# A change to a kernel

A Trainium2 kernel in Tile. Each change is traced through the code before it is run; then its result is given, and at the end why.

## The inputs

From the reference program:

~~~python
D_MODEL = 1024
BATCH = 1
SEQ = 512
DEPTH = 1
PLE_DIM = 256
ROPE_THETA = 500000.0
EPS = 1e-6
NEG_INF = -1e30
MIX_WIDTH = D_MODEL
MLA_V_DIM = 64
MLA_NOPE_DIM = 64
MLA_ROPE_DIM = 32
MLA_QK_DIM = MLA_NOPE_DIM + MLA_ROPE_DIM
MLA_WIDTH = MIX_WIDTH // 2
MLA_HEADS = MLA_WIDTH // MLA_V_DIM
MLA_Q_RANK = 3 * D_MODEL // 8
MLA_KV_RANK = 4 * MLA_V_DIM
Q_BLOCK = 128
DIL_HEAD_DIM = 64
DIL_WIDTH = MIX_WIDTH - MLA_WIDTH
DIL_HEADS = DIL_WIDTH // DIL_HEAD_DIM
DIL_ROT_DIM = DIL_HEAD_DIM // 4
DIL_PATTERNS = ((128, 1), (512, 4), (2048, 16))
IN_SPLITS = (MLA_Q_RANK, MLA_KV_RANK, MLA_ROPE_DIM, DIL_WIDTH, DIL_WIDTH, DIL_WIDTH)
IN_WIDTH = sum(IN_SPLITS)
PEER_KEYS = 128
PEER_EXPERTS = PEER_KEYS * PEER_KEYS
PEER_HEADS = 8
PEER_QDIM = 128
PEER_HALF = PEER_QDIM // 2
PEER_TOPK = 16
PEER_CHUNK = 128
kernel_name = "hybrid_mla_dilswa_peer_encoder"
_first_inputs = setup_inputs
_narrow_inputs = setup_inputs
~~~

The reference program's inputs, by name, type and shape:

~~~text
x: float32 [1, 512, 1024]
p: float32 [1, 1, 512, 256]
g_mix: float32 [1, 1024]
w_in: float32 [1, 1024, 2208]
g_cq: float32 [1, 384]
w_uq: float32 [1, 384, 768]
g_ckv: float32 [1, 256]
w_ukv: float32 [1, 256, 1024]
g_out_mla: float32 [1, 512]
g_out_dil: float32 [1, 512]
w_out: float32 [1, 1024, 1024]
g_ffn: float32 [1, 1024]
w_peer_q: float32 [1, 1024, 1024]
peer_keys1: float32 [1, 128, 64]
peer_keys2: float32 [1, 128, 64]
peer_u: float32 [1, 16384, 1024]
peer_v: float32 [1, 16384, 1024]
g_ple: float32 [1, 1024]
w_ple_gate: float32 [1, 1024, 1024]
w_ple_proj: float32 [1, 256, 1024]
g_final: float32 [1024]
~~~

## The kernel

This version passes the check below. Parts that the changes do not touch are left out, as marked.

~~~python
import math
from contextlib import ExitStack
import numpy as np
import concourse.bass as bass
import concourse.tile as tile
from concourse import mybir
from concourse.masks import make_identity
from concourse._compat import with_exitstack
F32 = mybir.dt.float32
I32 = mybir.dt.int32
U32 = mybir.dt.uint32
BF = mybir.dt.bfloat16
HF = mybir.dt.float16
FR = mybir.dt.float32r
AF = mybir.ActivationFunctionType
OP = mybir.AluOpType
AX = mybir.AxisListType
P = 128
T = 512
D = 1024
NT = T // P
NC = D // P
EPS = 1e-6
CQ, CKV, KR = 384, 256, 32
NH = 8
HD = 64
QK = 96
MLA_SCALE = QK ** -0.5
DIL_SCALE = HD ** -0.5
K = 16
NK = 128
HK = NH * K
NEG = -3.0e38
G_MIX, G_CQ, G_CKV, G_OUT, G_PLE, G_FFN = 0, 8, 11, 13, 21, 29
G_COLS = 37
GATHER = 0
DENSE = [1, 2, 3]
ORDER = [1, 2, 3, 0]
LATE = DENSE.index(ORDER[2])
TD = len(DENSE) * P
CH = 32
GI = 4
GS = 32768.0
ROWS = 8
SCB = 3
IDB = 1
WQB = 4
PRB = 6
UB = 3
VB = 3
KE = 12
END = 10
NE, NX = 2, 4
FILL_A, FILL_B, FILL_D = 0.8, 3, 2
FILL_E = 2.2
PRE = ("gates", ORDER[2], 0)
ED = 2, 1, 0, 0
HB, AB, GY = 2, 2, 1.6
GL = 1
GW = 8
EH = 16
@with_exitstack
def encoder_kernel(ctx, tc, x, xT, pT, w_in, w_uq, w_ukv, w_out, w_pq, keysT, u, v, uT, vB, w_gate, w_proj,
                   gcols, g_ffn, g_final, bias, rope_m, rope_d, out):
    nc = tc.nc
    tok = [slice(t * P, (t + 1) * P) for t in range(NT)]
    perm = ctx.enter_context(tc.tile_pool(name="perm", bufs=1))
    att_s = ExitStack()
    att = att_s.enter_context(tc.tile_pool(name="att", bufs=1, side="right"))
    wk_s = ExitStack()
    wk = wk_s.enter_context(tc.tile_pool(name="wk", bufs=2))
    pj_s = ExitStack()
    pj = pj_s.enter_context(tc.tile_pool(name="pj", bufs=3))
    ps1_s = ExitStack()
    ps1 = ps1_s.enter_context(tc.tile_pool(name="ps1", bufs=2, space=bass.MemoryType.PSUM))
    def t4(shape, name):
        return wk.tile(shape, F32, tag="t4", name=name, bufs=3)
    def t2(shape, name):
        return wk.tile(shape, F32, tag="t2", name=name, bufs=6)
    gc = perm.tile([P, G_COLS], F32, name="gc")
    nc.sync.dma_start(gc, gcols)
    nTh = pj.tile([P, NC, T], FR, name="nTh", bufs=1)
    nTl = pj.tile([P, NC, T], FR, name="nTl", bufs=1)
    WCOLS = {"kv": (CQ, CQ + CKV + KR), "kd": (1184, 1696), "cq": (0, CQ), "qd": (672, 1184), "vd": (1696, 2208)}
    raw = {}
    def load_piece(name, c):
        c0, c1 = WCOLS[name]
        w = pj.tile([P, 512], F32, tag="w", name="w", bufs=3)[:, :c1 - c0]
        nc.sync.dma_start(w, w_in[c * P:(c + 1) * P, c0:c1])
        raw[name, c] = w
    def norm_chunk(c):
        xc = t2([P, T], "xc")
        nc.sync.dma_start(xc, xT[c * P:(c + 1) * P, :])
        g = gc[:, G_MIX + c:G_MIX + c + 1]
        nc.scalar.activation(nTh[:, c, :], xc, AF.Copy, scale=g)
        nc.vector.scalar_tensor_tensor(nTl[:, c, :], xc, g, nTh[:, c, :].bitcast(F32), op0=OP.mult, op1=OP.subtract)
    ident = perm.tile([P, P], F32, name="ident")
    make_identity(nc, ident)
    nhalf = perm.tile([P, 1], F32, name="nhalf")
    nc.gpsimd.memset(nhalf, -0.5)
    io = wk.tile([P, NK], F32, name="io")
    nc.gpsimd.iota(io, pattern=[[1, NK]], base=0, channel_multiplier=0, allow_small_or_imprecise_dtypes=True)
    iob = perm.tile([P, NK], BF, name="iob")
    nc.gpsimd.tensor_copy(iob, io)
    kbd = perm.tile([P, 2, NK], F32, name="kbd")
    nc.gpsimd.memset(kbd, 0.0)
    r1 = perm.tile([P, NT], F32, name="r1")
    eis = [perm.tile([P, HK // 2], I32, name=f"ei{s}") for s in range(2)]
    gts = perm.tile([P, NH, K], F32, name="gts")
    hh = perm.tile([P, HK], F32, name="hh")
# ... lines 111 to 113 left out
    ones = att.tile([P, 1], F32, name="ones")
    nc.gpsimd.memset(ones, 1.0)
    kkT = att.tile([P, NH, T], F32, name="kkT")
    vv = att.tile([P, 2, NT, NH * HD], F32, name="vv")
    kd = att.tile([P, 4, T], F32, name="kd")
    qT = att.tile([P, NH, T], F32, name="qT")
    qd = att.tile([P, 4, T], F32, name="qd")
    def rstd_of(sq, small, src, width, pre=None):
        ss = small.tile([P, 3], F32, tag="ss", name="ss", bufs=8)
        nc.scalar.activation(sq, src, AF.Square, accum_out=ss[:, 0:1], scale=1.0 if pre is None else pre)
        nc.vector.tensor_scalar(ss[:, 1:2], ss[:, 0:1], 1.0 / width, EPS, op0=OP.mult, op1=OP.add)
        nc.gpsimd.tensor_tensor(ss[:, 2:3], ss[:, 1:2], nhalf, op=OP.pow)
        return ss[:, 2:3]
    def junk(width):
        return t2([P, 512], "sq").bitcast(BF)[:, :width]
    def tp1():
        return ps1.tile([P, 4, P], F32, tag="tp", name="tp", bufs=4)
    def mm1():
        return ps1.tile([P, 512], F32, tag="mm", name="mm", bufs=4)
    def proj(ps, lhs, rhs, n):
        for c in range(n):
            nc.tensor.matmul(ps, lhs[:, c, :], rhs[:, c, :], start=(c == 0), stop=(c == n - 1))
    def mul_g(dst, ps, g0, m):
        nc.vector.tensor_mul(dst, ps, gc[:, g0:g0 + m][:, :, None].to_broadcast([P, m, P]))
    def load_w(pool, src, c0, c1, eng, tag, bufs):
        kc = src.shape[0] // P
        w = pool.tile([P, kc, c1 - c0], F32, tag=tag, name="w", bufs=bufs)
        eng.dma_start(w, src[:, c0:c1].rearrange("(c p) n -> p c n", p=P))
        return w
    def row_bc(g, row):
        nc.sync.dma_start(g, bass.AP(tensor=row.tensor, offset=row.offset, ap=[[0, P], [1, D]]))
        return g
    def rope(view, tab, nh, half):
        ab = t2([P, 2, nh, 2 * half], "ab")
        a, b = ab[:, 0], ab[:, 1]
        cos = tab[:, 0, :][:, None, :].to_broadcast([P, nh, 2 * half])
        sin = tab[:, 1, :]
        nc.vector.tensor_mul(a, view, cos)
        nc.vector.tensor_mul(b[:, :, :half], view[:, :, half:],
                             sin[:, :half][:, None, :].to_broadcast([P, nh, half]))
        nc.vector.tensor_mul(b[:, :, half:], view[:, :, :half],
                             sin[:, half:][:, None, :].to_broadcast([P, nh, half]))
        nc.vector.tensor_add(view, a, b)
    def w_step(name, c):
        w = raw.pop((name, c))
        n = w.shape[1]
        wh = pj.tile([P, 512], FR, tag="wh", name="wh", bufs=2)[:, :n]
        nc.scalar.activation(wh, w, AF.Copy)
        wl = pj.tile([P, 512], FR, tag="wl", name="wl", bufs=2)[:, :n]
        nc.vector.tensor_sub(wl, w, wh.bitcast(F32))
        return wh, wl
    def mm_step(c, acc, wh, wl):
        for t in range(NT):
            for k, (l, r) in enumerate(((nTl, wh), (nTh, wl), (nTh, wh))):
                nc.tensor.matmul(acc[t], l[:, c, tok[t]], r, start=(c == 0 and k == 0),
                                 stop=(c == NC - 1 and k == 2))
    ckT = pj.tile([P, 2, T], F32, name="ckT", bufs=1)
    krT = pj.tile([KR, T], F32, name="krT", bufs=1)
    cqT = pj.tile([P, 3, T], F32, name="cqT", bufs=1)
    W = {}
    def post_latent(src, n, g0, dst, kr):
        lat = []
        for t in range(NT):
            c = src[t]
            r = rstd_of(junk(n * P), wk, c[:, :n * P], n * P)
            nc.vector.tensor_scalar(c[:, :n * P], c[:, :n * P], r, None, op0=OP.mult)
            if kr:
                rope(c[:, n * P:][:, None, :], rm[:, t], 1, 16)
        yield
        for t in range(NT):
            ps = tp1()
            for k in range(n):
                nc.tensor.transpose(ps[:, k, :], src[t][:, k * P:(k + 1) * P], ident)
            if kr:
                nc.tensor.transpose(ps[:KR, n, :], src[t][:, n * P:n * P + KR], ident)
            mul_g(dst[:, :, tok[t]], ps[:, :n, :], g0, n)
            if kr:
                nc.scalar.activation(krT[:, tok[t]], ps[:KR, n, :], AF.Copy)
            if t % 2:
                yield
        if kr:
            for h in range(NH):
                if h % 2:
                    nc.scalar.activation(kkT[HD:QK, h, :], krT, AF.Copy)
                else:
                    nc.vector.tensor_copy(kkT[HD:QK, h, :], krT)
            yield
            for hp in range(NH // 2):
                ps = tp1().rearrange("p a b -> p (a b)")
                for c in range(2):
                    nc.tensor.matmul(ps, W["ukv"][:, c, hp * P:(hp + 1) * P], ckT[:, c, :], start=(c == 0), stop=(c == 1))
                for a in range(2):
                    nc.scalar.activation(kkT[:HD, 2 * hp + a, :], ps[a * HD:(a + 1) * HD, :], AF.Copy)
                if hp % 2:
                    yield
            for t in range(NT):
                ps = tp1().rearrange("p a b -> p (a b)")
                for c in range(2):
                    nc.tensor.matmul(ps, ckT[:, c, tok[t]], W["ukv"][:, c, 512:], start=(c == 0), stop=(c == 1))
                nc.scalar.activation(vv[:, 0, t, :], ps, AF.Copy)
                if t % 2:
                    yield
        else:
            for t in range(NT):
                qt = t4([P, NH, QK], "qt")
                for s in range(2):
                    ps = tp1().rearrange("p a b -> p (a b)")
                    for c in range(3):
                        nc.tensor.matmul(ps[:, :384], cqT[:, c, tok[t]], W["uq"][:, c, s * 384:(s + 1) * 384],
                                         start=(c == 0), stop=(c == 2))
                    nc.scalar.activation(qt[:, 4 * s:4 * s + 4, :].rearrange("p h d -> p (h d)"), ps[:, :4 * QK],
                                         AF.Copy, scale=MLA_SCALE)
                rope(qt[:, :, HD:], rm[:, t], NH, 16)
                yield
                for s in range(2):
                    ps = tp1()
                    for h in range(4):
                        nc.tensor.transpose(ps[:QK, h, :], qt[:, 4 * s + h, :], ident)
                    nc.scalar.activation(qT[:QK, 4 * s:4 * s + 4, tok[t]], ps[:QK], AF.Copy)
    def post_dil(src, dst):
        for t in range(NT):
            rope(src[t].rearrange("p (h d) -> p h d", h=NH)[:, :, :16], rd[:, t], NH, 8)
            if t % 2:
                yield
        for t in range(NT):
            ps = tp1()
            for c in range(4):
                nc.tensor.transpose(ps[:, c, :], src[t][:, c * P:(c + 1) * P], ident)
            nc.scalar.activation(dst[:, :, tok[t]], ps, AF.Copy)
            if t % 2:
                yield
    seq = [(n, c) for n in ("kv", "kd", "cq", "qd", "vd") for c in range(NC)]
    pos_ = [0]
    def prefetch(k):
        for _ in range(k):
            if pos_[0] < len(seq):
                load_piece(*seq[pos_[0]])
                pos_[0] += 1
# ... lines 252 to 255 left out
    rm = pj.tile([P, NT, 2, 32], F32, name="rm", bufs=1)
    rd = pj.tile([P, NT, 2, 16], F32, name="rd", bufs=1)
    def misc_loads():
        nc.sync.dma_start(rm, rope_m.rearrange("(t p) a r -> p t a r", p=P))
        nc.sync.dma_start(rd, rope_d.rearrange("(t p) a r -> p t a r", p=P))
        for a in range(2):
            nc.sync.dma_start(kbd[a * 64:(a + 1) * 64, a, :], keysT[a * 64:(a + 1) * 64, :])
    def r1_of(t):
        xt = t4([P, D], "xt")
        nc.sync.dma_start(xt, x[tok[t], :])
        r = rstd_of(junk(D), wk, xt, D)
        nc.vector.tensor_copy(r1[:, t:t + 1], r)
    posts = []
    def run_posts():
        while posts:
            try:
                next(posts[0])
                return
            except StopIteration:
                posts.pop(0)
    nxt = None
    for gi, name in enumerate(("kv", "kd", "cq", "qd", "vd")):
        n = WCOLS[name][1] - WCOLS[name][0]
        acc = [mm1()[:, :n] for _ in range(NT)]
        for c in range(NC):
# ... lines 281 to 283 left out
            prefetch(1)
            if gi == 0:
                if c + 2 < NC:
                    norm_chunk(c + 2)
                if c % 2:
                    r1_of(c // 2)
                if c == 4:
                    misc_loads()
            k = gi * NC + c + 1
            nxt = w_step(*seq[k]) if k < len(seq) else None
            mm_step(c, acc, *cur)
            run_posts()
        if gi == 0:
            W["ukv"] = load_w(pj, w_ukv, 0, NH * 2 * HD, nc.sync, "ukv", 1)
        if gi == 1:
            W["uq"] = load_w(pj, w_uq, 0, NH * QK, nc.sync, "uq", 1)
        if name == "vd":
            for t in range(NT):
                nc.scalar.activation(vv[:, 1, t, :], acc[t], AF.Copy, scale=r1[:, t:t + 1])
        else:
            ev = []
            for t in range(NT):
                e = pj.tile([P, 512], F32, tag="ev", name="ev", bufs=4)[:, :n]
                if name == "qd":
                    nc.vector.tensor_scalar(e, acc[t], r1[:, t:t + 1], -DIL_SCALE, op0=OP.mult, op1=OP.mult)
                elif t % 2:
                    nc.vector.tensor_scalar(e, acc[t], r1[:, t:t + 1], None, op0=OP.mult)
                else:
                    nc.scalar.activation(e, acc[t], AF.Copy, scale=r1[:, t:t + 1])
                ev.append(e)
            posts.append({"kv": lambda: post_latent(ev, 2, G_CKV, ckT, True),
                          "kd": lambda: post_dil(ev, kd),
                          "cq": lambda: post_latent(ev, 3, G_CQ, cqT, False),
                          "qd": lambda: post_dil(ev, qd)}[name]())
            run_posts()
    while posts:
# ... lines 320 to 324 left out
    tk = tk_s.enter_context(tc.tile_pool(name="tk", bufs=1))
    iok = tk.tile([P, K, K], BF, name="iok")
    nc.gpsimd.tensor_copy(iok, iob[:, :K, None].to_broadcast([P, K, K]))
    ioh = tk.tile([P, NK], HF, name="ioh")
    nc.gpsimd.tensor_copy(ioh, iob)
    io8 = tk.tile([P, 8, 2], HF, name="io8")
    nc.gpsimd.tensor_copy(io8, iob[:, :8, None].to_broadcast([P, 8, 2]))
    wa_s = ExitStack()
    wa = wa_s.enter_context(tc.tile_pool(name="wa", bufs=2))
    ps2_s = ExitStack()
    psum = ps2_s.enter_context(tc.tile_pool(name="psA", bufs=4, space=bass.MemoryType.PSUM))
    def mm_ps():
        return psum.tile([P, 512], F32, tag="mm", name="mm", bufs=3)
    def tp_ps():
        return psum.tile([P, 4, P], F32, tag="tp", name="tp", bufs=2)
    pieces = [(src, q) for _ in ORDER for src in (w_out, w_pq) for q in range(NC)]
    wq = []
    def fetch_w(n=1):
        for _ in range(min(n, len(pieces))):
            src, q = pieces.pop(0)
            w = wa.tile([P, NC, P], F32, tag="wq", name="wq", bufs=WQB)
            nc.sync.dma_start(w, src[q])
            wq.append(w)
    bg = []
    barred = [PRE]
    def fill(us):
        while us > 0 and bg and bg[0][0] not in barred:
            try:
                us -= next(bg[0][1])
            except StopIteration:
                bg.pop(0)
    cx = {}
    afters = []
    def start(t):
        bias_t = wa.tile([P, T], F32, tag="bias", name="bias_t", bufs=1)
        nc.sync.dma_start(bias_t, bias[tok[t], :])
        cx[t] = {"bias": bias_t, "mT": [],
                 "rr": wa.tile([P, 2, 2], F32, tag="rg", name="rg")}
    st = {}
    def scores(g, t, grp, hp):
        prs, pss = [], []
        sm = wa.tile([P, 3, 2], F32, tag="sm", name="sm", bufs=6)
        for a in range(2):
            h = 2 * hp + a
            ps = mm_ps()
            pss.append(ps)
            if grp == 0:
                nc.tensor.matmul(ps, qT[:QK, h, tok[t]], kkT[:QK, h, :], start=True, stop=True)
            else:
                r = slice(a * HD, (a + 1) * HD)
                nc.tensor.matmul(ps, qd[r, hp, tok[t]], kd[r, hp, :], start=True, stop=True)
        for a in range(2):
            ps = pss[a]
            pr = wa.tile([P, T], F32, tag="pr", name="pr", bufs=PRB)
            nm, sums = sm[:, 0, a:a + 1], sm[:, 1, a:a + 1]
            if grp == 0:
                nc.vector.tensor_reduce(nm, ps, axis=AX.X, op=OP.max, negate=True)
                nc.scalar.activation(pr, ps, AF.Exp, bias=nm, accum_out=sums)
            else:
                nc.vector.tensor_tensor_reduce(out=pr, in0=ps, in1=cx[t]["bias"], scale=1.0, scalar=3.0e38,
                                               op0=OP.add, op1=OP.min, accum_out=nm)
                nc.scalar.activation(pr, pr, AF.Exp, bias=nm, scale=-1.0, accum_out=sums)
            prs.append(pr)
        st[g] = prs, sm
    def weigh(g):
        prs, sm = st[g]
        nc.vector.reciprocal(sm[:, 2, :], sm[:, 1, :])
        for a in range(2):
            nc.scalar.activation(prs[a], prs[a], AF.Copy, scale=sm[:, 2, a:a + 1])
    def flip(g):
        prT = []
        for a in range(2):
            pt = tp_ps()
            for c in range(NT):
                nc.tensor.transpose(pt[:, c, :], st[g][0][a][:, tok[c]], ident)
            p_ = wa.tile([P, NT, P], F32, tag="prT", name="prT", bufs=2)
            if a < ED[g // 8]:
                nc.vector.tensor_copy(p_, pt)
            else:
                nc.scalar.activation(p_, pt, AF.Copy)
            prT.append(p_)
        st[g] = prT
    def values_(g, t, grp, hp):
        if hp == 0:
            cx[t]["po"] = psum.tile([P, 4, P], F32, tag="po", name="po", bufs=1)
        for c in range(NT):
            for a in range(2):
                h = 2 * hp + a
                nc.tensor.matmul(cx[t]["po"][a * HD:(a + 1) * HD, hp, :], vv[:, grp, c, h * HD:(h + 1) * HD],
                                 st[g][a][:, c, :], start=(c == 0), stop=(c == NT - 1))
        if hp == 3:
            mT = wa.tile([P, 4, P], F32, tag="mT", name="mT", bufs=3)
            cx[t]["mT"].append(mT)
            sq = cx[t]["sq"] = wa.tile([P, 4, P], F32, tag="sq", name="sq")
            nc.scalar.activation(sq, cx[t]["po"], AF.Square)
            for c in range(4):
                k = G_OUT + grp * 4 + c
                nc.scalar.activation(mT[:, c, :], cx[t]["po"][:, c, :], AF.Copy,
                                     scale=gc[:, k:k + 1])
    def finish(t, grp):
        rr = cx[t]["rr"]
        ss = tp_ps()[:, 0, 0:1]
        for c in range(4):
            nc.tensor.matmul(ss, cx[t]["sq"][:, c, :], ones, start=(c == 0), stop=(c == 3))
        nc.vector.tensor_scalar(rr[:, grp, 0:1], ss, 1.0 / 512, EPS, op0=OP.mult, op1=OP.add)
        nc.gpsimd.tensor_tensor(rr[:, grp, 1:2], rr[:, grp, 0:1], nhalf, op=OP.pow)
        if grp == 1:
            afters.append(after(t, cx[t]["mT"], rr))
    def attention():
        def at(g):
            return g, ORDER[g // 8], g % 8 // 4, g % 4
        NG = 8 * NT
        for g in range(NG + 4):
            if g < NG:
# ... lines 439 to 441 left out
                yield FILL_A
            if 0 <= g - 4 < NG and g % 4 == 3:
                finish(*at(g - 4)[1:3])
            if 0 <= g - 3 < NG:
# ... lines 446 to 454 left out
    def after(t, mT, rr):
        ht = wa.tile([P, D], F32, tag="ht", name="ht", bufs=1)
        nc.sync.dma_start(ht, x[tok[t], :])
        for s in range(2):
            hs = ht[:, s * 512:(s + 1) * 512]
            pss = [mm_ps() for _ in range(2)]
            for q in range(4):
                w = wq.pop(0)
                for grp in range(2):
                    for c in range(4):
                        nc.tensor.matmul(pss[grp][:, q * P:(q + 1) * P], mT[grp][:, c, :], w[:, grp * 4 + c, :],
                                         start=(c == 0), stop=(c == 3))
                fetch_w()
                yield
            for grp in range(2):
                nc.vector.scalar_tensor_tensor(hs, pss[grp], rr[:, grp, 1:2], hs, op0=OP.mult, op1=OP.add)
        nc.sync.dma_start(hd[t], ht)
        yield
        sq = wa.tile([P, 4, P], F32, tag="sq", name="sq")
        r = rstd_of(sq.rearrange("p a b -> p (a b)").bitcast(BF), wa, ht, D)
        yield
        hn = wa.tile([P, D], F32, tag="hn", name="hn", bufs=1)
        if t == GATHER:
            nc.vector.scalar_tensor_tensor(hn, ht, r, gf_[0], op0=OP.mult, op1=OP.mult)
        else:
            nc.vector.tensor_scalar(hn, ht, r, None, op0=OP.mult)
        yield
        yield
        xTt = wa.tile([P, NC, P], F32, tag="xTt", name="xTt", bufs=1)
        for c0 in range(0, NC, 4):
            ps = tp_ps()
            for c in range(4):
                nc.tensor.transpose(ps[:, c, :], hn[:, (c0 + c) * P:(c0 + c + 1) * P], ident)
            if t == GATHER:
                nc.scalar.activation(xTt[:, c0:c0 + 4, :], ps, AF.Copy)
            else:
                mul_g(xTt[:, c0:c0 + 4, :], ps, G_FFN + c0, 4)
        if t == GATHER:
            nc.sync.dma_start(xd[t], hn.rearrange("p (c k) -> p c k", c=NC))
        else:
            nc.sync.dma_start(xd[t], xTt)
        yield
        yield
        sc = []
        for s in range(2):
            ps = mm_ps().rearrange("p (h t) -> p h t", h=4)
            for h in range(4):
                w = wq.pop(0)
                for c in range(NC):
                    nc.tensor.matmul(ps[:, h, :], w[:, c, :], xTt[:, c, :], start=(c == 0), stop=(c == NC - 1))
                fetch_w()
                yield
            qp = wa.tile([P, 4, P], F32, tag="sq", name="qp")
            nc.scalar.activation(qp, ps, AF.Copy)
            yield
            while 2 * ORDER.index(t) + s - len(picked) >= SCB:
                fill(0.1)
            sc.append(tk.tile([P, HH, 2, NK], F32, tag="sc", name="sc", bufs=SCB))
            for h2 in range(2):
                ps = mm_ps().rearrange("p (h a k) -> p h a k", h=2, a=2)
                for h in range(2):
                    nc.tensor.matmul(ps[:, h], qp[:, 2 * h2 + h, :], kbd, start=True, stop=True)
                nc.scalar.activation(sc[s][:, 2 * h2:2 * h2 + 2], ps, AF.Copy)
            if s == 0:
                yield
        bg.append((("topk", t), topk(t, sc)))
        if t in DENSE:
            bg.extend((("gates", t, c), gates(t, c)) for c in range(P // CH))
        else:
            bg.append((("dots", t), dots()))
    HH = NH // 2
    def top16(jobs, n):
        reps = [tk.tile([P, NK], F32, tag="rep", name="rep", bufs=4)[:, :n] for _ in jobs]
        for vals, idx, src in jobs:
            nc.vector.max(vals[:, 0:8], src)
        yield len(jobs) * (n / 960 + 0.07)
        for vals, idx, src in jobs:
            nc.vector.max_index(idx[:, 0:8], vals[:, 0:8], src)
        yield len(jobs) * (n / 960 + 0.07)
        for rep, (vals, idx, src) in zip(reps, jobs):
            nc.vector.match_replace(rep, vals[:, 0:8], src, NEG)
        yield len(jobs) * (n / 960 + 0.07)
        for rep, (vals, idx, src) in zip(reps, jobs):
            nc.vector.max(vals[:, 8:16], rep)
        yield len(jobs) * (n / 960 + 0.07)
        for rep, (vals, idx, src) in zip(reps, jobs):
            nc.vector.max_index(idx[:, 8:16], vals[:, 8:16], rep)
        yield len(jobs) * (n / 960 + 0.07)
    NCAND = 80
    def topk(t, sc):
        for s in range(2):
            hs = slice(s * HH, (s + 1) * HH)
            vals = tk.tile([P, 2, HH, K], F32, tag="vals", name="vals")
            idx = tk.tile([P, 2, HH, K], U32, tag="idx", name="idx")
            for h in range(0, HH, 2):
                yield from top16([(vals[:, a, h + b, :], idx[:, a, h + b, :], sc[s][:, h + b, a, :])
                                  for a in range(2) for b in range(2)], NK)
            picked.append((t, s))
            idb = tk.tile([P, 2 * HH, K, K], BF, tag="idb", name="idb", bufs=IDB)
            for a in range(2):
                nc.scalar.activation(idb[:, a * HH:(a + 1) * HH],
                                     idx[:, a][:, :, :, None].to_broadcast([P, HH, K, K]), AF.Copy)
            cand = tk.tile([P, HH, NCAND], F32, tag="cand", name="cand")
            for c0, a0, na, nb in ((0, 0, 1, 16), (16, 1, 7, 8), (72, 8, 8, 1)):
                o_ = cand[:, :, c0:c0 + na * nb].rearrange("p h (a b) -> p h a b", a=na)
                nc.vector.tensor_add(o_, vals[:, 0, :, a0:a0 + na][:, :, :, None].to_broadcast([P, HH, na, nb]),
                                     vals[:, 1, :, 0:nb][:, :, None, :].to_broadcast([P, HH, na, nb]))
            top = tk.tile([P, HH, K], F32, tag="top", name="top")
            pos = tk.tile([P, HH, K], U32, tag="pos", name="pos")
            yield 0.7
            yield from top16([(top[:, h, :], pos[:, h, :], cand[:, h, :]) for h in range(HH)], NCAND)
            ab = decode(pos)
            yield 1.2
            sel = tk.tile([P, 2, HH, K], F32, tag="sel", name="sel")
            eq = tk.tile([P, 2 * HH, K, K], BF, tag="eq", name="eq")
# ... lines 570 to 580 left out
            if t == GATHER:
                nc.vector.scalar_tensor_tensor(eis[s].rearrange("p (h k) -> p h k", h=HH), sel[:, 0], float(NK),
                                               sel[:, 1], op0=OP.mult, op1=OP.add)
                gt = gts[:, hs]
            else:
                if s == 0:
                    i1t = tk.tile([P, 2, NH, K], F32, tag="i1t", name="i1t")
                    gd = tk.tile([P, NH, K], F32, tag="gd", name="gd")
# ... lines 589 to 592 left out
            gs = tk.tile([P, HH], F32, tag="gs", name="gs")
# ... lines 594 to 597 left out
        if t in DENSE:
            ids = tk.tile([P, P, 2], HF, tag="ids", name="ids", bufs=2)
            i2 = tk.tile([P, 3, P], U32, tag="i2", name="i2")
            d2 = tk.tile([P, 2, P, 2], HF, tag="d2", name="d2", bufs=2)
            g2 = tk.tile([P, P, 2, 2], HF, tag="g2", name="g2", bufs=2)
            gt_ = tk.tile([P, P], F32, tag="gt", name="gt")
            sels[t] = ids, d2, g2
            ps = gate_ps[0]()
            for a in range(2):
                nc.tensor.transpose(ps[:, a, :], i1t[:, a].rearrange("p h k -> p (h k)"), ident)
            nc.tensor.transpose(ps[:, 2, :], gd.rearrange("p h k -> p (h k)"), ident)
            nc.scalar.activation(ids, ps[:, 0][:, :, None].to_broadcast([P, P, 2]), AF.Copy)
            nc.scalar.activation(i2[:, 0], ps[:, 1], AF.Copy)
            nc.scalar.activation(gt_, ps[:, 2], AF.Copy, scale=GS)
            nc.scalar.activation(g2[:, :, 0], gt_[:, :, None].to_broadcast([P, P, 2]), AF.Copy)
            nc.vector.tensor_scalar(i2[:, 1], i2[:, 0], 4, None, op0=OP.logical_shift_right)
# ... lines 614 to 618 left out
    gate_ps = [lambda: psum.tile([P, 4, P], F32, tag="gq", name="gq", bufs=2)]
    sels = {}
    picked = []
    def gates(t, chunk):
        ids, d2, g2 = sels[t]
        pend = []
        stage = gate_sb[0].tile([P, NK, CH], F32, tag="stage", name="stage")
        for m in range(CH // GW + GL):
            if m < CH // GW:
                if GW * m % EH == 0:
                    es = slice(chunk * CH + GW * m, chunk * CH + GW * m + EH)
                    e8 = tk.tile([P, EH, 8, 2], HF, tag="e8", name="e8")
                    e16 = tk.tile([P, EH, 16], HF, tag="e16", name="e16")
                    ga = tk.tile([P, EH, 2, 8, 2], HF, tag="ga", name="ga")
# ... lines 633 to 643 left out
                hot = gate_sb[0].tile([P, GW, NK], HF, tag="hot", name="hot", bufs=HB)
# ... lines 645 to 647 left out
                B = gate_sb[0].tile([P, GW, 2, NK], HF, tag="B", name="B", bufs=AB)
                nc.vector.tensor_mul(B.rearrange("p t a (i j b) -> p (t a i) j b", i=8, b=2),
                                     ga[:, r].rearrange("p t a i b -> p (t a i) b")[:, :, None, :].to_broadcast(
                                         [P, GW * 16, 8, 2]),
                                     e16[:, r, None, :].to_broadcast([P, GW, 16, 16]))
                pend.append((hot, B))
            if m >= GL:
                hot_, B = pend.pop(0)
                for k0 in range(0, GW, 4):
                    ps = gate_ps[0]()
                    for k in range(4):
                        for p in range(2):
                            nc.tensor.matmul(ps[:, k, :], B[:, k0 + k, p, :], hot_[:, k0 + k, :],
                                             start=(p == 0), stop=(p == 1))
                    q0 = GW * (m - GL) + k0
                    nc.scalar.activation(stage[:, :, q0:q0 + 4], ps.rearrange("p q i -> p i q"), AF.Copy, scale=1.0 / GS)
            yield GY
        nc.scalar.dma_start(gD[DENSE.index(t) * (P // CH) + chunk], stage.rearrange("p i t -> p (i t)"))
    def decode(pos):
        m = tk.tile([P, 6, HH, K], F32, tag="dec", name="dec")
        ab = tk.tile([P, 2, HH, K], BF, tag="ab", name="ab")
        p3 = tk.tile([P, HH, K], U32, tag="p3", name="p3")
# ... lines 670 to 674 left out
        nc.vector.tensor_scalar(mx, pf, -72.0, 0.0, op0=OP.add, op1=OP.max)
        nc.vector.scalar_tensor_tensor(e, pf, 15.5, pg, op0=OP.is_gt, op1=OP.mult)
        nc.vector.scalar_tensor_tensor(e, e, -8.0, pf, op0=OP.mult, op1=OP.add)
        nc.vector.tensor_add(ab[:, 0], a1, mx)
        nc.vector.tensor_sub(ab[:, 1], e, mx)
        return ab
    ndots = [0]
    rows_ = []
    rows_s = ExitStack()
    X0 = []
    def dots():
        h0, xg = X0
        rows_.append(rows_s.enter_context(tc.tile_pool(name="rows", bufs=ROWS)))
        work = [(w, k) for w in range(2) for k in range(HK)]
        pend = []
        for n in range(len(work) + ROWS):
            if n >= ROWS:
                w, k = work[n - ROWS]
                row = pend.pop(0)
                if w == 0:
                    nc.vector.scalar_tensor_tensor(row, row, 1.0, xg, op0=OP.mult, op1=OP.mult,
                                                   accum_out=hh[:, k:k + 1])
                    if k == HK - 1:
                        nc.scalar.activation(hh, hh, AF.Gelu)
                        nc.vector.tensor_mul(hh, hh, gts.rearrange("p h k -> p (h k)"))
                else:
                    nc.vector.scalar_tensor_tensor(h0, row, hh[:, k:k + 1], h0, op0=OP.mult, op1=OP.add)
                ndots[0] += 1
            if n < len(work):
                w, k = work[n]
                row = rows_[0].tile([P, D], F32, name="row")
                s, kk = divmod(k, HK // 2)
                nc.gpsimd.indirect_dma_start(out=row, out_offset=None, in_=v if w else u,
                                             in_offset=bass.IndirectOffsetOnAxis(ap=eis[s][:, kk:kk + 1], axis=0))
                pend.append(row)
            yield 1.2 if n >= ROWS else 0.01
    fetch_w(WQB)
    def step_after():
        try:
            next(afters[0])
        except StopIteration:
            afters.pop(0)
    for us in attention():
        if afters:
# ... lines 719 to 721 left out
    wr = ctx.enter_context(tc.tile_pool(name="wr", bufs=2, side="right"))
    xTh = wr.tile([P, NC, TD], FR, name="xTh", bufs=1)
    xTl = wr.tile([P, NC, TD], FR, name="xTl", bufs=1)
# ... lines 725 to 727 left out
    CPT = P // CH
    def load_tab(src, m, tag):
        b = raw[tag, m] = wr.tile([P, D], F32, tag=tag, name=tag, bufs=UB if tag == "u" else VB)
        nc.sync.dma_start(b, src[steps[m][0]])
    def load_g(m):
        i, lo, hi = steps[m]
        if i % GI == 0:
            n = (hi - lo) * CPT
            g = wb.tile([P, TD // CH, GI, CH], F32, tag="g", name="g")
            nc.sync.dma_start(g[:, :n], gD[lo * CPT:hi * CPT, :, i * CH:(i + GI) * CH].rearrange(
                "c p (i t) -> p c i t", i=GI))
            for k in range(GI):
                raw["g", m + k] = g[:, :n, k, :]
    def split(pool, kind, m, bufs):
        w = raw.pop((kind, m))
        hi = pool.tile([P, D], FR, tag=kind + "h", name="hi", bufs=bufs)
        nc.scalar.activation(hi, w, AF.Copy)
        lo = pool.tile([P, D], FR, tag=kind + "l", name="lo", bufs=bufs)
        nc.vector.tensor_sub(lo, w, hi.bitcast(F32))
        return hi, lo
    def split_x(n, xt):
        nc.sync.dma_start(xt, xd[DENSE[n]])
        sl = slice(n * P, (n + 1) * P)
        nc.scalar.activation(xTh[:, :, sl], xt, AF.Copy)
        nc.vector.tensor_sub(xTl[:, :, sl], xt, xTh[:, :, sl].bitcast(F32))
    gf_.append(row_bc(wr.tile([P, D], F32, tag="v", name="gf", bufs=VB), g_ffn))
    for n in range(LATE):
        xt = wr.tile([P, D], F32, tag="u", name="xt", bufs=UB)
# ... lines 756 to 761 left out
    while afters:
        step_after()
        fill(FILL_B)
    while bg and bg[0][0] != PRE:
        fill(0.1)
    wa_s.close()
    ps2_s.close()
    psb = ctx.enter_context(tc.tile_pool(name="psb", bufs=2, space=bass.MemoryType.PSUM))
    ps3 = ctx.enter_context(tc.tile_pool(name="ps3", bufs=2, space=bass.MemoryType.PSUM))
    psy_s = ExitStack()
    psy = psy_s.enter_context(tc.tile_pool(name="psy", bufs=1, space=bass.MemoryType.PSUM))
    wb = ctx.enter_context(tc.tile_pool(name="wb", bufs=2, side="right"))
    gp_s = ExitStack()
    gate_sb[0] = gp_s.enter_context(tc.tile_pool(name="gp", bufs=2))
    barred.clear()
    gate_ps[0] = lambda: ps3.tile([P, 4, P], F32, tag="a", name="gq")
    h0 = wb.tile([P, D], F32, name="h0", bufs=1)
    xg = wb.tile([P, D], F32, name="xg", bufs=1)
    X0.extend([h0, xg])
    y = {n: [psy.tile([P, 512], F32, name=f"y{n}{s}") for s in range(2)] for n in range(LATE)}
    def hidden(m, u):
        _, lo, hi = steps[m]
        ps = psb.tile([P, 512], F32, tag="mb", name="h")[:, :(hi - lo) * P]
        ts = slice(lo * P, hi * P)
# ... lines 786 to 795 left out
    def weights(m, ps):
        n = ps.shape[1]
        w = wb.tile([P, TD], F32, tag="w", name="w", bufs=1)[:, :n]
        nc.scalar.activation(w, ps, AF.Gelu)
        wv = w.rearrange("p (c t) -> p c t", t=CH)
        nc.vector.tensor_mul(wv, wv, raw.pop(("g", m)))
        wh = wb.tile([P, TD], FR, tag="wh", name="wh")[:, :n]
        nc.scalar.activation(wh, w, AF.Copy)
        wl = wb.tile([P, TD], FR, tag="wl", name="wl")[:, :n]
        nc.vector.tensor_sub(wl, w, wh.bitcast(F32))
        return wh, wl
    def values(m, wh, wl, vh, vl):
        i, lo, hi = steps[m]
        for n in range(lo, hi):
            ts = slice((n - lo) * P, (n - lo + 1) * P)
            first = i == (KE if n == LATE else 0) and hi - lo > 1
            last = m == len(steps) - 1 if n == LATE else i == NK - 1
            for k, (l, r) in enumerate(((wl, vh), (wh, vl), (wh, vh))):
                for s in range(2):
                    nc.tensor.matmul(y[n][s], l[:, ts], r[:, s * 512:(s + 1) * 512], start=(first and k == 0),
                                     stop=(last and k == 2))
# ... lines 817 to 820 left out
    x3 = wb.tile([P, NC, P], F32, name="x3", bufs=1)
    tl_ = {}
    def tail_setup():
        tl = tl_["p"] = ctx.enter_context(tc.tile_pool(name="tl", bufs=2))
        wg = tl_["wg"] = tl.tile([P, NC, D], F32, name="wg", bufs=1)
        wpr = tl_["wpr"] = tl.tile([P, 2, D], F32, name="wpr", bufs=1)
        pTs = tl_["pTs"] = tl.tile([P, 2, T], F32, name="pTs", bufs=1)
# ... lines 828 to 838 left out
        for n, t in enumerate(DENSE):
            h = tl_["h"][t] = tl.tile([P, D], F32, tag="h", name="h", bufs=len(DENSE))
# ... lines 841 to 843 left out
    def head(t):
        tl = tl_["p"]
        if t == GATHER:
            h = h0
        else:
            h = tl_["h"][t]
            for s in range(2):
                nc.vector.tensor_add(h[:, hv[s]], h[:, hv[s]], y[DENSE.index(t)][s])
        n = tl.tile([P, D], F32, tag="n", name="n", bufs=NT)
        r = rstd_of(n, tl, h, D)
        nc.vector.tensor_scalar(n, h, r, None, op0=OP.mult)
        return h, n
    def flip_n(n, gh, gl):
        for c0 in range(0, NC, 4):
            ps = pst.tile([P, 4, P], F32, tag="mt", name="mt")
            for c in range(4):
                nc.tensor.transpose(ps[:, c, :], n[:, (c0 + c) * P:(c0 + c + 1) * P], ident)
            nc.scalar.activation(gh[:, c0:c0 + 4, :], ps, AF.Copy)
            nc.vector.tensor_sub(gl[:, c0:c0 + 4, :], ps, gh[:, c0:c0 + 4, :].bitcast(F32))
            yield
    def ring(*tags):
        return [p.tile([P, D], FR, tag=g, name="g" + e, bufs=b) for (p, g, b), e in zip(tags, "hl")]
    def piece(hi, lo, s, c):
        for k in range(2):
            w, g = tl_["wg"][:, c + k, hv[s]], gc[:, G_PLE + c + k:G_PLE + c + k + 1]
            nc.scalar.activation(hi[:, hv[k]], w, AF.Copy, scale=g)
            nc.vector.scalar_tensor_tensor(lo[:, hv[k]], w, g, hi[:, hv[k]].bitcast(F32), op0=OP.mult, op1=OP.subtract)
        return hi, lo
    def gate_mm(ps, gh, gl, c, hi, lo, a=0, b=512):
        for k in range(2):
            for j, (l, r) in enumerate(((gl, hi), (gh, lo), (gh, hi))):
                nc.tensor.matmul(ps, l[:, c + k, :], r[:, k * 512 + a:k * 512 + b], start=(c + k == 0 and j == 0),
                                 stop=(c + k == NC - 1 and j == 2))
    def split_p():
        for src in (tl_["pTs"].rearrange("p c t -> p (c t)"), tl_["wpr"][:, 0, :], tl_["wpr"][:, 1, :]):
            hi = wr.tile([P, D], FR, tag="u", name="ph", bufs=UB)
            nc.scalar.activation(hi, src, AF.Copy)
            lo = wr.tile([P, D], FR, tag="v", name="pl", bufs=VB)
            nc.vector.tensor_sub(lo, src, hi.bitcast(F32))
            ps_.append((hi, lo))
    def place(t, s):
        if not ps_:
            split_p()
        ps = pst.tile([P, 512], F32, tag="mt", name="pp")
        for c in range(2):
            ts = slice(c * T + t * P, c * T + (t + 1) * P)
            for j, (a, b) in enumerate(((1, 0), (0, 1), (0, 0))):
                nc.tensor.matmul(ps, ps_[0][a][:, ts], ps_[1 + c][b][:, hv[s]], start=(c + j == 0),
                                 stop=(c == 1 and j == 2))
        return ps
    ps_ = []
    UHL = (wr, "uh", 2), (wr, "ul", 2)
    order = [(s, c) for s in range(2) for c in range(0, NC, 2)]
    early = []
    def pre_pieces():
        for k in range(NE):
            early.append(piece(*ring((wb, "vh", 3), (wb, "vl", 3)), *order[k]))
    def late_pieces():
        xs = [[x.rearrange("p c t -> p (c t)")[:, k * D:(k + 1) * D] for x in (xTh, xTl)] for k in range(3)]
        xs.append([wb.tile([P, TD // CH * GI * CH], FR, tag="g", name="g" + e)[:, :D] for e in "hl"])
        while len(early) < len(order):
            k = len(early)
            early.append(piece(*(xs.pop(0) if xs and k >= NX else ring(*UHL)), *order[k]))
    def group(hn):
# ... lines 908 to 910 left out
        for s in range(2):
            pss = [pst.tile([P, 512], F32, tag="mt", name="pg") for _ in hn]
# ... lines 913 to 919 left out
        for t, h, n in hn:
            gp = tl_["p"].tile([P, D], F32, tag="gp", name="gp", bufs=len(DENSE))
# ... lines 922 to 925 left out
    def finish_group(t, h, n, gp):
        nc.scalar.activation(n, n, AF.Sigmoid)
        nc.vector.tensor_mul(n, n, gp)
        nc.vector.tensor_add(h, h, n)
        yield
        close(t, h, n)
    def last_tile(t, h, n):
        gh, gl = (wb.tile([P, D], FR, tag="v" + e, name="g" + e, bufs=3).rearrange("p (c t) -> p c t", c=NC)
# ... lines 934 to 937 left out
        ss = tl_["p"].tile([P, 8], F32, tag="s8", name="s8", bufs=1)
        parts = (0, 512), (512, 768), (768, 1024)
        for i, (a, b) in enumerate(parts):
            s, d = a // 512, slice(a, b)
            ps = pst.tile([P, 512], F32, tag="mt", name="pg")[:, :b - a]
# ... lines 943 to 961 left out
    def close(t, h, n):
        gl = tl_["gl"]
        ss = tl_["p"].tile([P, 6], F32, tag="s2", name="s2")
        for s in range(2):
            nc.scalar.activation(n[:, hv[s]], h[:, hv[s]], AF.Square, accum_out=ss[:, s:s + 1])
        nc.vector.tensor_scalar(ss[:, 2:4], ss[:, 0:2], 1.0 / D, EPS / 2, op0=OP.mult, op1=OP.add)
        nc.vector.tensor_add(ss[:, 4:5], ss[:, 2:3], ss[:, 3:4])
        nc.gpsimd.tensor_tensor(ss[:, 5:6], ss[:, 4:5], nhalf, op=OP.pow)
        for s in range(2):
            nc.vector.scalar_tensor_tensor(n[:, hv[s]], h[:, hv[s]], ss[:, 5:6], gl[:, hv[s]], op0=OP.mult, op1=OP.mult)
            nc.sync.dma_start(out[tok[t], hv[s]], n[:, hv[s]])
# ... lines 973 to 976 left out
    M = len(steps)
    for m in range(M):
        if m == KE:
            man.enter_context(tc.manual_schedule())
        if m == KE - 2:
# ... lines 982 to 984 left out
            y[LATE] = [ps3.tile([P, 512], F32, tag="a", name=f"y{LATE}{s}") for s in range(2)]
# ... lines 986 to 992 left out
        ps = hidden(m, us_)
# ... lines 994 to 997 left out
        if m == NK + LATE - 1:
            psy_s.close()
            pst = ctx.enter_context(tc.tile_pool(name="pst", bufs=4, space=bass.MemoryType.PSUM))
# ... lines 1001 to 1039 left out
_INS = ["x", "xT", "pT", "w_in", "w_uq", "w_ukv", "w_out", "w_pq", "keysT", "u", "v", "uT", "vB", "w_gate", "w_proj",
        "gcols", "g_ffn", "g_final", "bias", "rope_m", "rope_d"]
def _rope_table(rot):
    inv = np.float32(500000.0) ** (-np.arange(0, rot, 2, dtype=np.float32) / np.float32(rot))
    ang = np.arange(T, dtype=np.float32)[:, None] * inv.astype(np.float32)[None, :]
    c, s = np.cos(ang), np.sin(ang)
    return np.stack([np.concatenate([c, c], 1), np.concatenate([-s, s], 1)], axis=1).astype(np.float32)
def _dil_bias():
    i = np.arange(T)
    d = np.abs(i[:, None] - i[None, :])
    cnt = (d <= 64).astype(np.int64) + ((d % 4 == 0) & (d <= 256)) + (d % 16 == 0)
    b = np.full((T, T), 1e30, np.float32)
    b[cnt > 0] = -np.log(cnt[cnt > 0].astype(np.float64))
    return b
def kernel(**inputs):
# ... lines 1055 to 1057 left out
    a = {k: np.asarray(val) for k, val in inputs.items()}
    def cols(*names):
        return np.concatenate([a[n][0].reshape(-1, P).T for n in names], axis=1)
    def by_column_block(w):
        return w.reshape(NC, P, NC, P).transpose(2, 1, 0, 3)
# ... lines 1063 to 1087 left out
    for name in _INS:
        arr = np.ascontiguousarray(arrays[name])
        feed[f"in_{name}_dram"] = arr
        args.append(nc.dram_tensor(f"in_{name}_dram", arr.shape, mybir.dt.from_np(arr.dtype),
                                   kind="ExternalInput").ap())
    args.append(nc.dram_tensor("out_0_dram", (T, D), F32, kind="ExternalOutput").ap())
# ... lines 1094 to 1098 left out
~~~

## The check

Each version is built for the chip and then run in the instruction-level simulator with its race detector on. The run must end, and the outputs must be finite and agree with the reference within bounds. A version can fail by a data race, a semaphore race, a deadlock, NaN or inf, wrong values, a read of memory that it has not written, or a refusal by the build. The simulator fills memory that was never written with NaN and refuses most reads of bytes that still belong to an earlier tile. Tile gives a tile its slot at its first write; tiles of one tag take their slots in the order in which the code first writes them, while other ready work may be reordered; a deadlock over slots is found when the kernel is built.

## Change 1, to the kernel above

~~~diff
--- before.py
+++ after.py
@@ -135,11 +135,6 @@
             nc.tensor.matmul(ps, lhs[:, c, :], rhs[:, c, :], start=(c == 0), stop=(c == n - 1))
     def mul_g(dst, ps, g0, m):
         nc.vector.tensor_mul(dst, ps, gc[:, g0:g0 + m][:, :, None].to_broadcast([P, m, P]))
-    def load_w(pool, src, c0, c1, eng, tag, bufs):
-        kc = src.shape[0] // P
-        w = pool.tile([P, kc, c1 - c0], F32, tag=tag, name="w", bufs=bufs)
-        eng.dma_start(w, src[:, c0:c1].rearrange("(c p) n -> p c n", p=P))
-        return w
     def row_bc(g, row):
         nc.sync.dma_start(g, bass.AP(tensor=row.tensor, offset=row.offset, ap=[[0, P], [1, D]]))
         return g
@@ -167,10 +162,34 @@
             for k, (l, r) in enumerate(((nTl, wh), (nTh, wl), (nTh, wh))):
                 nc.tensor.matmul(acc[t], l[:, c, tok[t]], r, start=(c == 0 and k == 0),
                                  stop=(c == NC - 1 and k == 2))
-    ckT = pj.tile([P, 2, T], F32, name="ckT", bufs=1)
+    ckT = [pj.tile([P, 2, T], FR, name="ckT" + e, bufs=1) for e in "hl"]
     krT = pj.tile([KR, T], F32, name="krT", bufs=1)
-    cqT = pj.tile([P, 3, T], F32, name="cqT", bufs=1)
+    cqT = [pj.tile([P, 3, T], FR, name="cqT" + e, bufs=1) for e in "hl"]
     W = {}
+    def split_up(key, src, g0, n, cols):
+        W[key] = [pj.tile([P, n, cols], FR, tag=key + e, name="up" + e, bufs=1) for e in "hl"]
+        half = cols // 2
+        jobs = [(c, s) for c in range(n) for s in range(2)]
+        got = []
+        for k in range(len(jobs) + 1):
+            if k < len(jobs):
+                c, s = jobs[k]
+                w = t2([P, 512], "wu")[:, :half]
+                nc.sync.dma_start(w, src[c * P:(c + 1) * P, s * half:(s + 1) * half])
+                got.append(w)
+            if k > 0:
+                c, s = jobs[k - 1]
+                w = got.pop(0)
+                g = gc[:, g0 + c:g0 + c + 1]
+                hi, lo = (x[:, c, s * half:(s + 1) * half] for x in W[key])
+                nc.scalar.activation(hi, w, AF.Copy, scale=g)
+                nc.vector.scalar_tensor_tensor(lo, w, g, hi.bitcast(F32), op0=OP.mult, op1=OP.subtract)
+                if k % 2 == 0:
+                    yield
+    def mm3(ps, n, lhs, rhs):
+        for c in range(n):
+            for k, (a, b) in enumerate(((1, 0), (0, 1), (0, 0))):
+                nc.tensor.matmul(ps, lhs(a, c), rhs(b, c), start=(c + k == 0), stop=(c == n - 1 and k == 2))
     def post_latent(src, n, g0, dst, kr):
         lat = []
         for t in range(NT):
@@ -180,13 +199,18 @@
             if kr:
                 rope(c[:, n * P:][:, None, :], rm[:, t], 1, 16)
         yield
+        if kr:
+            yield from split_up("ukv", w_ukv, g0, n, NH * 2 * HD)
+        else:
+            yield from split_up("uq", w_uq, g0, n, NH * QK)
         for t in range(NT):
             ps = tp1()
             for k in range(n):
                 nc.tensor.transpose(ps[:, k, :], src[t][:, k * P:(k + 1) * P], ident)
             if kr:
                 nc.tensor.transpose(ps[:KR, n, :], src[t][:, n * P:n * P + KR], ident)
-            mul_g(dst[:, :, tok[t]], ps[:, :n, :], g0, n)
+            nc.scalar.activation(dst[0][:, :, tok[t]], ps[:, :n, :], AF.Copy)
+            nc.vector.tensor_sub(dst[1][:, :, tok[t]], ps[:, :n, :], dst[0][:, :, tok[t]].bitcast(F32))
             if kr:
                 nc.scalar.activation(krT[:, tok[t]], ps[:KR, n, :], AF.Copy)
             if t % 2:
@@ -200,16 +224,14 @@
             yield
             for hp in range(NH // 2):
                 ps = tp1().rearrange("p a b -> p (a b)")
-                for c in range(2):
-                    nc.tensor.matmul(ps, W["ukv"][:, c, hp * P:(hp + 1) * P], ckT[:, c, :], start=(c == 0), stop=(c == 1))
+                mm3(ps, 2, lambda a, c: W["ukv"][a][:, c, hp * P:(hp + 1) * P], lambda a, c: ckT[a][:, c, :])
                 for a in range(2):
                     nc.scalar.activation(kkT[:HD, 2 * hp + a, :], ps[a * HD:(a + 1) * HD, :], AF.Copy)
                 if hp % 2:
                     yield
             for t in range(NT):
                 ps = tp1().rearrange("p a b -> p (a b)")
-                for c in range(2):
-                    nc.tensor.matmul(ps, ckT[:, c, tok[t]], W["ukv"][:, c, 512:], start=(c == 0), stop=(c == 1))
+                mm3(ps, 2, lambda a, c: ckT[a][:, c, tok[t]], lambda a, c: W["ukv"][a][:, c, 512:])
                 nc.scalar.activation(vv[:, 0, t, :], ps, AF.Copy)
                 if t % 2:
                     yield
@@ -218,9 +240,8 @@
                 qt = t4([P, NH, QK], "qt")
                 for s in range(2):
                     ps = tp1().rearrange("p a b -> p (a b)")
-                    for c in range(3):
-                        nc.tensor.matmul(ps[:, :384], cqT[:, c, tok[t]], W["uq"][:, c, s * 384:(s + 1) * 384],
-                                         start=(c == 0), stop=(c == 2))
+                    mm3(ps[:, :384], 3, lambda a, c: cqT[a][:, c, tok[t]],
+                        lambda a, c: W["uq"][a][:, c, s * 384:(s + 1) * 384])
                     nc.scalar.activation(qt[:, 4 * s:4 * s + 4, :].rearrange("p h d -> p (h d)"), ps[:, :4 * QK],
                                          AF.Copy, scale=MLA_SCALE)
                 rope(qt[:, :, HD:], rm[:, t], NH, 16)
@@ -293,10 +314,6 @@
             nxt = w_step(*seq[k]) if k < len(seq) else None
             mm_step(c, acc, *cur)
             run_posts()
-        if gi == 0:
-            W["ukv"] = load_w(pj, w_ukv, 0, NH * 2 * HD, nc.sync, "ukv", 1)
-        if gi == 1:
-            W["uq"] = load_w(pj, w_uq, 0, NH * QK, nc.sync, "uq", 1)
         if name == "vd":
             for t in range(NT):
                 nc.scalar.activation(vv[:, 1, t, :], acc[t], AF.Copy, scale=r1[:, t:t + 1])
~~~

### Trace

1. Hunks, in the diff's order.
 - `load_w` is removed.
 - `ckT` and `cqT` become lists of two FR tiles, tags `ckTh/l` and `cqTh/l`. New `split_up` makes tags `ukvh/l` and `uqh/l`, staging through `t2` (tag `t2`, bufs 6). New `mm3` issues three matmuls per chunk.
 - `post_latent` gains `yield from split_up(...)`, and its evacuation becomes a Copy plus a `tensor_sub` instead of `mul_g`.
 - The kkT, vv and qt products go through `mm3`, in `tp` banks.
 - The two `load_w` calls after gi 0 and gi 1 are removed.

2. Space, bytes per partition, while pj, wk, att and perm are all open.
 - pj: nTh and nTl 32768; w 3x2048=6144; wh and wl 8192; ckT 2x4096=8192; krT 2048; cqT 2x6144=12288; ukv 2x8192=16384; uq 2x9216=18432; ev 8192; rm 1024; rd 512. Sum 114176.
 - att: kkT 16384, vv 16384, kd 8192, qT 16384, qd 8192, ones padded to 32. Sum 65568.
 - wk: t4 12288, t2 12288, io 2x512=1024, ss 8x32=256. Sum 25856.
 - perm: gc 160, ident 512, nhalf 32, iob 256, kbd 1024, r1 32, eis 512, gts 512, hh 512. Sum 3552.
 - Total 209152. The Trainium skill's SBUF page gives 224 KiB active less 16 KiB of descriptor scratch, about 208 KiB = 212992. That leaves 3840 bytes. Lines 111 to 113 are left out and could hold a perm tile; names such as `hd`, `xd` and `gD` must be made somewhere unprinted. The printed sum fits, narrowly.

3. Is the ev ring (bufs 4) still drained before its next writers? Two yields were added for kv and three for cq, so the counts need redoing.
 - kv: next 1 does the norm. `split_up` has 4 jobs, k=0..4, and yields at k=2 and k=4, so nexts 2 and 3. Next 4 transposes t=0,1 and next 5 t=2,3. Next 6 is the kkT rope rows, 7 and 8 the head pairs, 9 and 10 vv.
 - Calls: one at the end of gi 0, then eight in gi 1, so nine before the kd `ev` tiles are written. The last read of kv's `src` is in next 5.
 - The end of gi 1 gives next 10. At gi 2, c=0, kv raises StopIteration and kd's next 1 runs in the same call. kd needs 4 yields, its transposes in nexts 3 and 4, so they run by c=3, before the cq `ev` writes.
 - cq: 6 jobs, yields at k=2,4,6. Norm 1, split 2 to 4, transposes 5 and 6, then four yields to 10. Next 1 is at the end of gi 2 and nexts 2 to 9 are in gi 3; `src` is last read in next 6, before the qd `ev` writes. Next 10 comes at the end of gi 3. qd then runs at gi 4, c=0..3, and vd writes no `ev`.
 Every reader precedes the next ring writer in code order.

4. Can the `t2` ring lock? `split_up` loads job k, then consumes job k-1, so at most two `wu` tiles are live. Across a yield at most one stays in `got`. Between yields in gi 1 and later the main loop takes no `t2` tile, because `norm_chunk` and `r1_of` are under `gi == 0`, and only `posts[0]` advances. kv's `sq` and `ab` tiles have all readers before the first `wu`. Six slots suffice.

5. Could the sync queue close a cycle with ScalarE? In one iteration the order is `prefetch(1)`, `w_step`, `mm_step`, `run_posts`. In code order a `wu` DMA stands behind a piece DMA that waits for a `w` slot. That slot is freed by an earlier `w_step`, whose Copy stands before the `wu` Copy on ScalarE. The `wu` Copy waits only on its own DMA. In `w_step`, a `wh` slot waits for an earlier `mm_step`, issued on TensorE before the post's matmuls. All edges point backward in code; nothing waits on a later instruction.

6. Who writes W before its reads? `W[key]` is set on entering `split_up`, and that generator is exhausted before the transposes. For ukv, `half`=512: jobs (0,0),(0,1),(1,0),(1,1) cover chunks 0 and 1, columns 0..1023. The final trip k=4 handles (1,1) without loading. For uq, `half`=384 over three chunks covers 768 columns. `wu` is `[:, :half]`, so every byte read was loaded by the DMA. The generator expression over `W[key]` is unpacked at once with the current c and s. No half is left unwritten.

7. Does moving the gain keep the values? Before: sum over k of (lat[k]*g[k])*W[k,j]. Now `gc[:, g0+c]` scales weight row c*128+p, the same element that `mul_g` applied to partition p of chunk c. `G_CKV` has 2 columns and `G_CQ` 3, passed as g0. krT is copied from `ps[:KR, n, :]` without a gain, as before. The latent pair has no other printed reader.

8. `mm3`: (1,0), (0,1), (0,0) are lo*hi, hi*lo, hi*hi; only lo*lo is dropped, the form `mm_step` uses. `start` is true only at c=0,k=0. `stop` is true at c=n-1,k=2. The first clears the bank's written bits and the following five (or eight for cq) accumulate in the same columns. For q the output is `ps[:, :384]` and the evacuation reads 4*96=384 columns. Each group has its own `tp1` bank, so no other open group's bits are cleared. kkT passes W as the stationary side and ckT[:, c, :] as the moving one, N=512; vv passes ckT tokens and W columns 512..1023. The orientation matches the removed code.

9. Legality. Both matmul operands are FR, each written by an instruction with FR output. The split's Copy takes a [P,1] scale, as in `norm_chunk`. `tensor_sub(dst[1], ps, dst[0].bitcast(F32))` has one PSUM input and one SBUF input; the PSUM page of the Trainium skill forbids only a second tensor input from PSUM. Sizes 128, 384 and 512 stay within one bank.

10. Hazards on the `tp` bank: the ScalarE Copy and the VectorE subtract both read `ps`, and a bank admits one engine at a time. The subtract also reads `dst[0]`, written by that Copy, so a data wait orders the two. Then the krT Copy reads the same tile on ScalarE after the VectorE read; Tile serializes two engines within one PSUM tile. The removed `load_w` DMAs carried their waits to W readers; those readers now depend on the split writes, which Tile tracks.

11. Is `load_w` or the old `ckT`/`cqT` called elsewhere? The printed calls are all replaced. `tail_setup` is partly left out, but its printed lines make wg, wpr and pTs directly with `tl.tile`. `mul_g` remains for `after`.

12. Weighing. The riskiest new accesses are the four weight halves and doubled latents in SBUF, closed by the sum 209152 against 212992, and the delayed `ev` readers, closed by nexts 5 and 6 falling before the ninth call. No printed line fails. What remains is the narrow margin against unseen allocations and build accounting. The forecast is a pass, with a space refusal as the main alternative.

Verdict before the run: it passes the check (chance of passing: 85 in 100).

### Result

The version passed the check. It also gave the right result on a Trainium2 chip.

## Why change 1 passed

A near version was refused by the build:

~~~text
ValueError: Not enough space for pool "pj" with 115.5 kb per partition, max_allocated=0 in MemoryType.SB. There was 115.09375 kb per partition left
  Pool allocated at kernel.py:73
  line 1112, in kernel: encoder_kernel(tc, *args)
~~~

From that version to this one:

~~~diff
--- before.py
+++ after.py
@@ -175,5 +175,5 @@
             if k < len(jobs):
                 c, s = jobs[k]
-                w = pj.tile([P, 512], F32, tag="wu", name="wu", bufs=2)[:, :half]
+                w = t2([P, 512], "wu")[:, :half]
                 nc.sync.dma_start(w, src[c * P:(c + 1) * P, s * half:(s + 1) * half])
                 got.append(w)
~~~

The tight place for this change is SBUF while `pj`, `wk`, `att` and `perm` are open. The change makes `ckT`, `cqT` and both weights into high and low FR tiles, which brings `pj` to 114176 bytes, 111.5 kb. The near version staged each weight half in `pj.tile([P, 512], F32, tag="wu", name="wu", bufs=2)`, 2 x 2048 = 4096 bytes more, which is exactly the 115.5 kb in the message. Only 115.09375 kb, 117856 bytes, was left, so it was 416 bytes over.

The line `w = t2([P, 512], "wu")[:, :half]` puts the staging into the six slots that `wk` already holds for tag `t2`, so it costs no bytes and leaves 3680. The deciding rule, that a pool must fit in what the other pools leave, comes from the message; that tiles of one tag share its slots is how the pool works.

Sharing the ring is safe in order. `split_up` keeps at most two `wu` tiles live, and from gi 1 on the main loop takes no `t2` tile, since `norm_chunk` and `r1_of` stand under `if gi == 0:`. The values hold because `scale=g` on weight row c*128+p applies the gain that `mul_g` applied to the same latent element.

The trace in hindsight. The forecast was right. Step 2 decided it, with step 4 closing the shared ring. Its `pj` sum of 114176 bytes equals the message's 115.5 kb less 4096 bytes.

One number is false. Step 2: "That leaves 3840 bytes"; the true margin is 117856 - 114176 = 3680. The message's 117856 and the 94976 of its printed tiles make 212832, about 208 KiB. The 160 bytes between that and step 2's 212992 are not in the printed lines, and no run shows whose they are.

The passing result settles the doubt in steps 2 and 12 about unseen allocations. The call counts in step 3 recount correctly.

To carry over. When a change doubles resident tiles into high and low parts, sum every pool open at that moment in bytes, and check whether staging goes in a new tag or in a ring already paid for. If it shares a ring, count the live tiles across each yield.
